# A change to a kernel

A Trainium2 kernel in Tile. Each change is traced through the code before it is run; then its result is given, and at the end why.

## The inputs

From the reference program:

~~~python
D_MODEL = 1024
BATCH = 1
SEQ = 1024
DEPTH = 1
CHUNK = 64
QBLK = 128
EPS = 1e-6
NEG = -1e30
SSM_WIDTH = D_MODEL
SSM_GROUP = 16
SSM_GROUPS = SSM_WIDTH // SSM_GROUP
SSM_STATE = 64
DT_MIN = 1e-3
DT_MAX = 1e-1
N_HEADS = 8
HEAD_DIM = 128
N_KV_HEADS = 2
Q_PER_KV = N_HEADS // N_KV_HEADS
ATT_WIDTH = N_HEADS * HEAD_DIM
KV_WIDTH = N_KV_HEADS * HEAD_DIM
IDX_HEADS = 16
IDX_DIM = 64
TOPK_MAX = 256
ROPE_THETA = 500000.0
ATT_ROT = HEAD_DIM // 4
IDX_ROT = IDX_DIM // 4
FFN_HIDDEN = -(-8 * D_MODEL // (3 * 256)) * 256
SPLIT_SIZES = (SSM_WIDTH, ATT_WIDTH, KV_WIDTH, KV_WIDTH, IDX_HEADS * IDX_DIM, IDX_DIM, IDX_HEADS, D_MODEL, D_MODEL)
IN_WIDTH = SSM_WIDTH + ATT_WIDTH + 2 * KV_WIDTH + IDX_HEADS * IDX_DIM + IDX_DIM + IDX_HEADS + 2 * D_MODEL
kernel_name = 'hybrid_s5_dsa_gated_block'
_drawn_inputs = setup_inputs
def setup_inputs(seed: int = 0) -> dict:
    key = jax.random.key(seed)
    ks = jax.random.split(key, 19)
    f32 = jnp.float32
    G, P, C = SSM_GROUPS, SSM_STATE, SSM_GROUP
    def nrm(k, shape, scale):
        return jax.random.normal(k, shape, f32) * scale
    x = nrm(ks[0], (BATCH, SEQ, D_MODEL), 1.0)
    norm1_g = 1.0 + nrm(ks[1], (DEPTH, D_MODEL), 0.02)
    w_in = nrm(ks[2], (DEPTH, D_MODEL, IN_WIDTH), D_MODEL ** -0.5)
    a_re = -0.5 * jnp.exp(nrm(ks[3], (DEPTH, G, P), 0.02))
    a_im = math.pi * jnp.arange(P, dtype=f32) + nrm(ks[4], (DEPTH, G, P), 0.02)
    log_dt = jax.random.uniform(ks[5], (DEPTH, G), f32, math.log(DT_MIN), math.log(DT_MAX))
    b_re = nrm(ks[6], (DEPTH, G, P, C), (2 * C) ** -0.5)
    b_im = nrm(ks[7], (DEPTH, G, P, C), (2 * C) ** -0.5)
    c_re = nrm(ks[8], (DEPTH, G, C, P), P ** -0.5)
    c_im = nrm(ks[9], (DEPTH, G, C, P), P ** -0.5)
    d_skip = nrm(ks[10], (DEPTH, G, C), 1.0)
    w_glu = nrm(ks[11], (DEPTH, SSM_WIDTH, SSM_WIDTH), SSM_WIDTH ** -0.5)
    w_branch_a = nrm(ks[12], (DEPTH, SSM_WIDTH, D_MODEL), SSM_WIDTH ** -0.5)
    w_branch_b = nrm(ks[13], (DEPTH, ATT_WIDTH, D_MODEL), ATT_WIDTH ** -0.5)
    w_out = nrm(ks[14], (DEPTH, D_MODEL, D_MODEL), D_MODEL ** -0.5)
    norm2_g = 1.0 + nrm(ks[15], (DEPTH, D_MODEL), 0.02)
    w_ffn_in = nrm(ks[16], (DEPTH, D_MODEL, 2 * FFN_HIDDEN), D_MODEL ** -0.5)
    w_ffn_out = nrm(ks[17], (DEPTH, FFN_HIDDEN, D_MODEL), FFN_HIDDEN ** -0.5)
    norm_f_g = 1.0 + nrm(ks[18], (D_MODEL,), 0.02)
    return {'x': x, 'norm1_g': norm1_g, 'w_in': w_in, 'a_re': a_re, 'a_im': a_im, 'log_dt': log_dt,
            'b_re': b_re, 'b_im': b_im, 'c_re': c_re, 'c_im': c_im, 'd_skip': d_skip, 'w_glu': w_glu,
            'w_branch_a': w_branch_a, 'w_branch_b': w_branch_b, 'w_out': w_out, 'norm2_g': norm2_g,
            'w_ffn_in': w_ffn_in, 'w_ffn_out': w_ffn_out, 'norm_f_g': norm_f_g}
def setup_inputs(seed=0):
    import zlib
    import numpy as np
    out = dict(_drawn_inputs(seed))
    spreads = {}
    factors = {'norm1_g': 5.656,
     'a_re': 8.0,
     'a_im': 2.877,
     'log_dt': 2.972,
     'b_re': 4.045,
     'b_im': 4.095,
     'c_re': 4.086,
     'c_im': 4.062,
     'norm2_g': 3.934,
     'norm_f_g': 2.908}
    for name, (base, spread) in spreads.items():
        noise = np.random.default_rng([zlib.crc32(name.encode()), seed]).standard_normal(out[name].shape)
        drawn = base * np.exp(spread * noise) if base else spread * noise
        out[name] = __import__('jax').numpy.asarray(drawn.astype(out[name].dtype))
    for name, factor in factors.items():
        out[name] = (out[name] * factor).astype(out[name].dtype)
    return out
~~~

## The kernel

This version passes the check below. Parts that the changes do not touch are left out, as marked.

~~~python
import math
from contextlib import ExitStack
import concourse.bass as bass
import concourse.tile as tile
from concourse import mybir
from concourse._compat import with_exitstack
F32 = mybir.dt.float32
F32R = mybir.dt.float32r
I32 = mybir.dt.int32
BF16 = mybir.dt.bfloat16
AF = mybir.ActivationFunctionType
OP = mybir.AluOpType
AX = mybir.AxisListType
PSUM = bass.MemoryType.PSUM
P = 128
D = 1024
L = 1024
KT = 8
# ... lines 19 to 24 stand in the diff
T_KI, T_V, T_U, T_Q, T_QI, T_GA, T_GB, T_GLU, T_BRA, T_BRB, T_OUT, T_FFN = (
    0, 3, 5, 13, 21, 29, 37, 45, 53, 61, 69, 77)
C2A, C2B = 0.0019352436065673828, 6.357301884918343e-08
I2PH, I2PL = 0.15911865234375, 3.629074853961356e-05
DBG = {}
@with_exitstack
def block_kernel(ctx, tc, xT, gv, wk, wfo, rope, s5s, s5b, s5c, ldt, dsk, cst, cm, out):
    nc = tc.nc
    V, S, G, PE, SP = nc.vector, nc.scalar, nc.gpsimd, nc.tensor, nc.sync
    def dbg(name, ap):
        if name in DBG:
            SP.dma_start(out=DBG[name], in_=ap)
    const = ctx.enter_context(tc.tile_pool(name="const", bufs=1))
    dram = ctx.enter_context(tc.tile_pool(name="dram", bufs=1, space=bass.MemoryType.DRAM))
    wp = ctx.enter_context(tc.tile_pool(name="wp", bufs=2))
    pg = ctx.enter_context(tc.tile_pool(name="pg", bufs=4, space=PSUM))
    px = ctx.enter_context(tc.tile_pool(name="px", bufs=4, space=PSUM))
    ident = const.tile([P, P], F32, name="ident")
    S.dma_start(out=ident, in_=cst[0])
    gvt = const.tile([P, 3, KT], F32, name="gvt")
    S.dma_start(out=gvt, in_=gv)
    ones = const.tile([P, 1], F32, name="ones")
    V.memset(ones, 1.0)
    def dm(eng, out, in_):
        eng.dma_start(out=out.bitcast(F32), in_=in_.bitcast(F32))
    def r32(ap):
        return ap.bitcast(F32)
    def load_w(t, kt=KT, src=None):
        raw = wp.tile([P, KT, P], F32, tag="raw", name="raw")
        SP.dma_start(out=raw[:, :kt], in_=wk[t] if src is None else src)
        hi = wp.tile([P, KT, P], F32R, tag="whi", name="whi")
        lo = wp.tile([P, KT, P], F32R, tag="wlo", name="wlo")
        S.copy(hi[:, :kt], raw[:, :kt])
        V.tensor_tensor(lo[:, :kt], raw[:, :kt], r32(hi[:, :kt]), op=OP.subtract)
        return hi, lo
    def rstd_bcast(pool, ss, dst, cols):
        n = (cols.stop - cols.start) // P
        sm = px.tile([P, 512], F32, tag="x", name="ssm")
        for j in range(n):
            PE.matmul(sm[:, j:j + 1], ss[:, cols.start + j * P:cols.start + (j + 1) * P], ones,
                      start=True, stop=True)
        v = pool.tile([P, 8], F32, tag="rs_v", name="rs_v")
        r = pool.tile([P, 8], F32, tag="rs_r", name="rs_r")
        t = pool.tile([P, 8], F32, tag="rs_t", name="rs_t")
        v, r, t = v[:, :n], r[:, :n], t[:, :n]
        V.tensor_scalar(v, sm[:, :n], 1.0 / D, EPS, op0=OP.mult, op1=OP.add)
        S.activation(t, v, AF.Sqrt)
        V.reciprocal(r, t)
        V.tensor_tensor(t, r, r, op=OP.mult)
# ... lines 74 to 84 stand in the diff
    for i in range(2, 8):
        off.append(off[-1] + P * (i + 1))
    mp = tc.alloc_tile_pool(name="mp", bufs=1)
    sc = mp.tile([P, off[-1]], F32, name="sc")
    seg = lambda i: sc[:, off[i - 2]:off[i - 1]]
# ... lines 90 to 110 stand in the diff
                V.tensor_scalar(xg, x, gvt[:, 0, k:k + 1], None, op0=OP.mult)
                S.copy(h_hi[:, k], xg)
                V.tensor_tensor(h_lo[:, k], xg, r32(h_hi[:, k]), op=OP.subtract)
                if k == 0:
                    G.tensor_tensor(ss, x, x, op=OP.mult)
# ... lines 116 to 123 stand in the diff
    qscr = dram.tile([KT, P, 8, 2, P], F32R, name="qscr")
# ... lines 125 to 132 stand in the diff
    wq = ip.tile([P, 6, 16], F32, name="wq")
    def split(hi, lo, src):
        S.copy(hi, src)
        V.tensor_tensor(lo, src, r32(hi), op=OP.subtract)
    def split_rb(hi, lo, ps, c):
        t = ep.tile([P, 512], F32, tag="et", name="et")[:, :c.stop - c.start]
        V.tensor_tensor(t, ps, rb[:, c], op=OP.mult)
# ... lines 140 to 150 stand in the diff
                PE.matmul(ps, hi[:, k], act[1][:, k, c], start=False, stop=False)
                PE.matmul(ps, lo[:, k], act[0][:, k, c], start=False, stop=(k == KT - 1))
            evac(c, ps)
    H = (h_hi, h_lo)
    def hilo(width=L):
        hi = ep.tile([P, L], F32R, tag="eh", name="eh")
        lo = ep.tile([P, L], F32R, tag="el", name="el")
        return hi[:, :width], lo[:, :width]
    def table(tag, k, c):
        t = rp.tile([P, 512], F32, tag=tag, name=tag)[:, :c.stop - c.start]
        S.dma_start(out=t, in_=rope[k, :, c])
        return t
    def job_ki(ws):
        ra = rp.tile([P, L], F32, tag="t3", name="ra")
        def evac(c, ps):
            c0, s0 = table("t0", 0, c), table("t1", 1, c)
            G.tensor_tensor(c0, c0, rb[:, c], op=OP.mult)
            G.tensor_tensor(s0, s0, rb[:, c], op=OP.mult)
            xs = rp.tile([P, 512], F32, tag="t4", name="xs")
            V.tensor_tensor(ra[:, c], ps, c0, op=OP.mult)
            for q in range(4):
                o = q ^ 1
                S.copy(xs[32 * q:32 * q + 32], ps[32 * o:32 * o + 32])
            V.tensor_tensor(xs, xs, s0, op=OP.mult)
            V.tensor_tensor(ra[:, c], ra[:, c], xs, op=OP.add)
        gemm(ws, H, evac)
        dbg("t0", ra)
        hi, lo = hilo()
        split(hi, lo, ra)
        for part, t, kk in ((0, hi, ki1), (1, lo, ki2)):
            dm(SP, kk[0:64], t[64:128])
            dm(SP, kk[64:128], t[64:128])
# ... lines 183 to 189 stand in the diff
            t = split_rb(hi[:, c], lo[:, c], ps, c)
            if j == 0:
# ... lines 192 to 198 stand in the diff
                dm(SP, kscr[part, 1, 32:48], t[112:128])
            else:
                dm(SP, kscr[part, 1, 48:128], t[0:80])
        if j == 0:
            S.activation(wq.rearrange("p i h -> p (i h)"), pw[:, :96], AF.Copy, scale=0.25)
    def rope2(x1, x2, c, s):
        n = x1.shape[1]
        t1 = rp.tile([P, 512], F32, tag="t4", name="t1")[:, :n]
        t2 = rp.tile([P, 512], F32, tag="t5", name="t2")[:, :n]
        V.tensor_tensor(t1, x2, s, op=OP.mult)
        G.tensor_tensor(t2, x1, s, op=OP.mult)
        V.tensor_tensor(x1, x1, c, op=OP.mult)
        V.tensor_tensor(x1, x1, t1, op=OP.subtract)
        G.tensor_tensor(x2, x2, c, op=OP.mult)
        V.tensor_tensor(x2, x2, t2, op=OP.add)
    QC = [slice(256, 640), slice(640, 1024)]
    def heads_job(base, b1, b2, tab, chunks, w, t0, put):
        def jobs(b):
            xt = rp.tile([P, L], F32, tag=("t2" if b == b1 else "t3"), name="xt")[:, :w]
            gemm(load_w(base + b), H, lambda c, ps: V.tensor_tensor(xt[:, c.start - t0:c.stop - t0], ps, rb[:, c], op=OP.mult), chunks)
            state[b] = xt
            if b == b2:
                for c in chunks:
                    o = slice(c.start - t0, c.stop - t0)
                    rope2(state[b1][:, o], state[b2][:, o], table("t0", tab, c), table("t1", tab + 1, c))
                for bb in (b1, b2):
                    hi, lo = hilo(w)
                    split(hi, lo, state[bb])
                    put(bb, hi, lo)
        def plain(b):
            hi, lo = hilo(w)
            gemm(load_w(base + b), H,
                 lambda c, ps: split_rb(hi[:, c.start - t0:c.stop - t0], lo[:, c.start - t0:c.stop - t0], ps, c), chunks)
# ... lines 232 to 235 left out
    def put_qi(b, hi, lo):
        for part, t in ((0, hi), (1, lo)):
            dm(SP, qiscr[part, 8 * b:8 * b + 8].rearrange("d h t -> (d h) t"), t)
    def put_q(b, hi, lo):
        for part, t in ((0, hi), (1, lo)):
            dm(SP, qscr[:, 16 * b:16 * b + 16, :, part, :].rearrange("i d h t -> (d h) i t"),
               t.rearrange("p (i t) -> p i t", i=8))
    def job_u(b):
        o = ep.tile([P, L], F32, tag="eh", name="uo")
        gemm(load_w(T_U + b), H,
             lambda c, ps: S.copy(o.rearrange("p (s c) -> p s c", s=8)[:, :, c.start // 8:c.stop // 8],
                                  ps.rearrange("p (c s) -> p s c", s=8)))
        ov = o.rearrange("p (s c) -> p s c", s=8)
        G.tensor_tensor(ov, ov, rb.rearrange("p (c s) -> p s c", s=8), op=OP.mult)
        SP.dma_start(out=uscr[b].rearrange("s r c -> r s c"), in_=o.rearrange("p (s c) -> p s c", s=8))
# ... lines 251 to 257 stand in the diff
        gemm(load_w(T_V + d), H, lambda c, ps: V.tensor_tensor(o[:, c], ps, rb[:, c], op=OP.mult))
        hi, lo = hilo()
        for c in range(2):
            pv = px.tile([P, 512], F32, tag="x", name="pv")
            for j in range(4):
                PE.transpose(pv[:, j * P:(j + 1) * P], o[:, (4 * c + j) * P:(4 * c + j + 1) * P], ident)
            split(hi[:, c * 512:(c + 1) * 512], lo[:, c * 512:(c + 1) * 512], pv)
        for part, t in ((0, hi), (1, lo)):
            dm(SP, vscr[part, :, :, d * P:(d + 1) * P].rearrange("k p d -> p k d"),
               t.rearrange("p (k d) -> p k d", k=8))
    def pieces(i):
# ... lines 269 to 271 left out
        return [slice(j * w, (j + 1) * w) for j in range(n)]
    def job_idx(h):
        st = ip.tile([P, 768], F32R, tag="st", name="st", bufs=2)
        dm(SP, st, qiscr[:, :, h].rearrange("a d t -> (a d) t"))
        for i in range(2, 8):
            for c in pieces(i):
                n = c.stop - c.start
                ps = px.tile([P, 512], F32, tag="x", name="ips")[:, :n]
                r = ip.tile([P, 512], F32, tag="r", name="r", bufs=3)[:, :n]
                q = st[:, (i - 2) * P:(i - 1) * P]
                PE.matmul(ps, q, ki1[:, c], start=True, stop=False)
                PE.matmul(ps, q, ki2[:, c], start=False, stop=True)
                S.activation(r, ps, AF.Relu, scale=0.125)
                V.scalar_tensor_tensor(seg(i)[:, c], r, wq[:, i - 2, h:h + 1], seg(i)[:, c],
                                       op0=OP.mult, op1=OP.add)
# ... lines 287 to 289 left out
    scp = tc.alloc_tile_pool(name="scp", bufs=1, side="right")
# ... lines 291 to 305 left out
    def s5_consts():
        with tc.tile_pool(name="sct", bufs=1, side="right") as tp:
            n_t = [0]
            def T():
                n_t[0] += 1
                return tp.tile([P, GR], F32, name=f"c{n_t[0]}")
# ... lines 312 to 343 left out
            dt, x, th = T(), T(), T()
# ... lines 345 to 411 left out
            rl, p8, rest = T(), T(), T()
# ... lines 413 to 421 left out
    def s5_half(b, hf, sp, U):
# ... lines 423 to 426 left out
        W = [P, 4, P]
        def T(tag, bufs=1):
            return sp.tile(W, F32, tag=tag, name=tag, bufs=bufs)
# ... lines 430 to 432 left out
        SP.dma_start(out=bb, in_=s5b[:, :, gs])
        SP.dma_start(out=cc, in_=s5c[:, :, gs])
# ... lines 435 to 446 left out
        pt = px.tile(W, F32, tag="x", name="s5t")
        for g in range(4):
            PE.transpose(pt[:, g], bt[:, g].rearrange("p s c -> p (s c)"), ident)
        S.copy(ba, pt)
        pk = px.tile(W, F32, tag="x", name="s5k")
        for g in range(4):
            PE.matmul(pk[:16, g], bt[:, g, 7], ct1[:, g, 0:8], start=True, stop=True)
        kt = sp.tile([16, 4, P], F32, tag="kt", name="kt")
        dd = sp.tile([16, 4, 16], F32, tag="dd", name="dd")
        V.tensor_tensor(dd, dk[:, gs, None].to_broadcast([16, 4, 16]),
                        ident[:16, None, :16].to_broadcast([16, 4, 16]), op=MU)
        S.copy(kt[:, :, 16:], pk[:16, :, 16:])
        V.tensor_tensor(kt[:, :, :16], pk[:16, :, :16], dd, op=AD)
        tp = toep[hf]
        for s_ in range(8):
            SP.dma_start(out=tp[16 * s_:16 * s_ + 16, :, 16 * s_:], in_=kt[:, :, :P - 16 * s_])
        yield
        t1, t2, t3 = T("t1"), T("t2"), T("t3")
        cb = cvec[:, None, :].to_broadcast(W)
        gt(t1, cb, qh[:, gs, None].to_broadcast(W), op=MU)
        gt(t2, cb, ql[:, gs, None].to_broadcast(W), op=MU)
        gt(t3, t1, t2, op=AD)
        V.tensor_scalar(t3, t3, MAGIC, MAGIC, op0=AD, op1=SU)
        gt(t1, t1, t3, op=SU)
        gt(t1, t1, t2, op=AD)
        sn, cs = T("sn"), T("cs")
        V.tensor_scalar(t1, t1, 0.5, -0.5, op0=OP.min, op1=OP.max)
        S.activation(t2, t1, AF.Abs)
        S.activation(sn, t1, AF.Sin, scale=tps)
        S.activation(cs, t2, AF.Sin, scale=-TWO_PI_S, bias=hpi)
        yield
# ... lines 478 to 484 stand in the diff
        gt(a1, a1, a2, op=SU)
        for g in range(4):
            V.tensor_tensor_scan(a1[:, g], r8[:, g0 + g:g0 + g + 1].to_broadcast([P, P]), a1[:, g], 0.0,
                                 op0=MU, op1=AD)
        V.tensor_tensor(a2[:64], a1[64:], sn[64:], op=MU)
        V.tensor_tensor(a2[64:], a1[:64], sn[:64], op=MU)
        gt(a1, a1, cs, op=MU)
        gt(a1, a1, a2, op=AD)
        yield
        py = px.tile(W, F32, tag="x", name="s5y")
        for g in range(4):
            PE.matmul(py[:, g], tp[:, g], U[:, hf * 4 + g], start=True, stop=False)
            PE.matmul(py[:, g, 1:], ct1[:, g, 1:9], a1[:, g, :P - 1], start=False, stop=True)
        ys = sp.tile(W, F32, tag="ys", name="ys")
        S.copy(ys, py)
        SP.dma_start(out=yscr[b][:, hf * 4:hf * 4 + 4], in_=ys)
        yield
    def s5_batch(b, sp):
        U = sp.tile([P, 8, P], F32, tag="U", name="U", bufs=1)
        SP.dma_start(out=U, in_=uscr[b].rearrange("s (ci g) c -> (s ci) g c", g=8))
        for hf in range(2):
            yield from s5_half(b, hf, sp, U)
    def topk():
        bits = tk.tile([P, 6], I32, name="bits")
        cand = tk.tile([P, 6], I32, name="cand")
# ... lines 510 to 539 stand in the diff
            V.tensor_scalar(cnt[:, i - 2:i - 1], cnt[:, i - 2:i - 1], -1.0, float(TOPK), op0=OP.mult, op1=OP.add)
            V.scalar_tensor_tensor(eq[:, :n], pre[:, :n], cnt[:, i - 2:i - 1], eq[:, :n],
                                   op0=OP.is_le, op1=OP.mult)
            V.scalar_tensor_tensor(x, x, -1.0, eq[:, :n], op0=OP.add, op1=OP.add)
# ... lines 544 to 551 stand in the diff
            V.tensor_tensor(t[:, c], t[:, c], sg[:, c], op=OP.mult)
# ... lines 553 to 560 stand in the diff
        gt_ = gate_in(0, m)
        def evac(c, ps):
            V.tensor_tensor(gt_[:, c], ps, gt_[:, c], op=OP.mult)
        gemm(load_w(T_BRA + m), ya, evac)
        SP.dma_start(out=mascr[m], in_=gt_)
    def attn(i, g, kk, vv, at, ob):
        nk = P * (i + 1)
        scale = 1.0 / math.sqrt(128.0)
        q = at.tile([P, 4, 2, P], F32R, tag="q", name="q", bufs=2)
        dm(SP, q, qscr[i, :, 4 * g:4 * g + 4])
        mask = cmz[:, P * (1 - i):] if i < 2 else seg(i)
# ... lines 572 to 578 stand in the diff
                PE.matmul(ps, q[:, h, 0], kk[:, 0, g, c], start=True, stop=False)
                PE.matmul(ps, q[:, h, 0], kk[:, 1, g, c], start=False, stop=False)
                PE.matmul(ps, q[:, h, 1], kk[:, 0, g, c], start=False, stop=True)
                V.tensor_tensor_reduce(p[:, c], ps, mask[:, c], scale=scale,
                                       scalar=(-3e38 if n == 0 else mx[:, h, n - 1:n]),
                                       op0=OP.add, op1=OP.max, accum_out=mx[:, h, n:n + 1])
            n = len(pc)
            V.tensor_scalar(mx[:, h, 2:3], mx[:, h, n - 1:n], -1.0, None, op0=OP.mult)
            S.activation(p[:, :nk], p[:, :nk], AF.Exp, bias=mx[:, h, 2:3], accum_out=mx[:, h, 3:4])
            V.reciprocal(mx[:, h, 3:4], mx[:, h, 3:4])
# ... lines 589 to 597 stand in the diff
            tl = at.tile([P, 512], F32R, tag="tl", name="tl", bufs=2)
            split(th, tl, pt)
            d = slice(g * P, (g + 1) * P)
            PE.matmul(po, vv[:, 0, kb, d], th, start=(kb == 0), stop=False)
            PE.matmul(po, vv[:, 0, kb, d], tl, start=False, stop=False)
# ... lines 603 to 614 stand in the diff
            V.tensor_tensor(gt_[:, c], gt_[:, c], ma[:, c], op=OP.add)
# ... lines 616 to 622 stand in the diff
            add_sq(x2[:, m, c], ss[:, c], m == 0)
        gemm(load_w(T_OUT + m), mg, evac)
    def add_sq(x, ss, first):
# ... lines 626 to 636 stand in the diff
        def evac(c, ps):
            V.tensor_tensor(sl[:, c], sl[:, c], ps, op=OP.mult)
            split(hi[:, c], lo[:, c], sl[:, c])
        gemm(load_w(T_FFN + FT + j), tiles, evac)
        return hi, lo
    def job_fout(m, k0, acts, x2, ss):
        n = len(acts)
        hi, lo = load_w(0, n, wfo[m][:, k0:k0 + n])
        for c in HALVES:
            ps = pg.tile([P, 512], F32, tag="g", name="g")
            for k in range(n):
                PE.matmul(ps, hi[:, k], acts[k][0][:, c], start=(k == 0), stop=False)
                PE.matmul(ps, hi[:, k], acts[k][1][:, c], start=False, stop=False)
                PE.matmul(ps, lo[:, k], acts[k][0][:, c], start=False, stop=(k == n - 1))
            V.tensor_tensor(x2[:, m, c], ps, x2[:, m, c], op=OP.add)
            if ss is not None:
                add_sq(x2[:, m, c], ss[:, c], m == 0)
    def drain(it):
# ... lines 655 to 675 stand in the diff
            yield from g
# ... lines 677 to 733 stand in the diff
    if "ao" in DBG:
        dm(SP, DBG["ao"][0], ob[0])
        dm(SP, DBG["ao"][1], ob[1])
    mgp = tc.alloc_tile_pool(name="mgp", bufs=1, side="right")
    mg = (mgp.tile([P, KT, L], F32R, name="mg_hi"), mgp.tile([P, KT, L], F32R, name="mg_lo"))
# ... lines 739 to 744 stand in the diff
    ss = xp2.tile([P, L], F32, name="ss2")
    rb = xp2.tile([P, L], F32, name="rb2")
    for m in range(8):
        job_out(m, mg, x2, ss)
    mgp.release()
# ... lines 750 to 758 stand in the diff
    k0 = 0
    for n in (6, 6, 5, 5):
        acts = [job_ffn(k0 + j, h2, act) for j in range(n)]
        for m in range(8):
# ... lines 763 to 777 stand in the diff
    f = np.float32
    a = {k: np.asarray(v) for k, v in inputs.items()}
    w = a["w_in"][0]
    C = _COLS
    d_k = lambda h, lo, hi: [C["k"] + h * 128 + d for d in range(lo, hi)]
    ki_order = list(range(8)) + list(range(16, 40)) + list(range(8, 16)) + list(range(40, 64))
    t0 = (d_k(0, 0, 16) + d_k(1, 0, 16) + d_k(0, 16, 32) + d_k(1, 16, 32) + [C["ki"] + d for d in ki_order])
# ... lines 785 to 788 left out
    cols = t0 + t1 + t2 + list(range(C["v"], C["v"] + 256))
    cols += [C["u"] + j for j in perm_u]
    cols += [C["q"] + h * 128 + d for d in range(128) for h in range(8)]
    cols += [C["qi"] + h * 64 + d for d in ki_order for h in range(16)]
    cols += list(range(C["ga"], C["ga"] + 1024)) + list(range(C["gb"], C["gb"] + 1024))
    pu = np.array(perm_u)
    mats = [w[:, cols], a["w_glu"][0][pu][:, pu], a["w_branch_a"][0][pu], a["w_branch_b"][0], a["w_out"][0],
            a["w_ffn_in"][0]]
    big = np.concatenate(mats, axis=1)
    nt = big.shape[1] // 128
    wk = np.ascontiguousarray(big.reshape(8, 128, nt, 128).transpose(2, 1, 0, 3))
    wfo = np.ascontiguousarray(a["w_ffn_out"][0].reshape(22, 128, 8, 128).transpose(2, 1, 0, 3))
    xT = np.ascontiguousarray(a["x"][0].T)
# ... lines 802 to 811 left out
    c0 = np.concatenate([ca, ca, ca, ca, ci, one, ci, one])
# ... lines 813 to 829 left out
    return dict(xT=xT, gv=gv, wk=wk, wfo=wfo, rope=rope, s5s=s5s, s5b=s5b, s5c=s5c, ldt=ldt, dsk=dsk,
                cst=cst, cm=cm)
# ... lines 832 to 844 left out
~~~

## The check

Each version is built for the chip and then run in the instruction-level simulator with its race detector on. The run must end, and the outputs must be finite and agree with the reference within bounds. A version can fail by a data race, a semaphore race, a deadlock, NaN or inf, wrong values, a read of memory that it has not written, or a refusal by the build. The simulator fills memory that was never written with NaN and refuses most reads of bytes that still belong to an earlier tile. Tile gives a tile its slot at its first write; tiles of one tag take their slots in the order in which the code first writes them, while other ready work may be reordered; a deadlock over slots is found when the kernel is built.

## Change 1, to the kernel above

~~~diff
--- before.py
+++ after.py
@@ -19,6 +19,9 @@
 EPS = 1e-6
 NEG = -1e30
 TOPK = 256
+NA = 4
+TINY = 2.0 ** -126
+SIGN = -(1 << 31)
 LIM = -4.9999996974480125e+29
 FFN = 2816
 FT = FFN // P
@@ -74,11 +77,13 @@
         V.tensor_tensor(t, t, v, op=OP.mult)
         V.tensor_scalar(t, t, -0.5, 1.5, op0=OP.mult, op1=OP.add)
         V.tensor_tensor(r, r, t, op=OP.mult)
-        bc = px.tile([P, 512], F32, tag="x", name="bc")
-        for j in range(n):
-            PE.matmul(bc[:, j * P:(j + 1) * P], r[:, j:j + 1].to_broadcast([P, P]), ident,
-                      start=True, stop=True)
-        S.copy(dst[:, cols], bc[:, :n * P])
+        for j0 in range(0, n, 4):
+            w = min(4, n - j0)
+            bc = px.tile([P, 512], F32, tag="x", name="bc")
+            for j in range(w):
+                PE.matmul(bc[:, j * P:(j + 1) * P], r[:, j0 + j:j0 + j + 1].to_broadcast([P, P]), ident,
+                          start=True, stop=True)
+            S.copy(dst[:, cols.start + j0 * P:cols.start + (j0 + w) * P], bc[:, :w * P])
     H0, H1 = slice(0, 512), slice(512, 1024)
     HALVES = [H0, H1]
     off = [0]
@@ -90,21 +95,18 @@
     cmz = mp.tile([P, 256], F32, name="cmz")
     V.memset(cmz[:, :P], 0.0)
     S.dma_start(out=cmz[:, P:], in_=cm)
-    G.memset(sc, 0.0)
-    for i in range(2, 8):
-        G.tensor_tensor(seg(i)[:, i * P:], seg(i)[:, i * P:], cmz[:, P:], op=OP.add)
     tk = tc.alloc_tile_pool(name="tk", bufs=1)
     hp = tc.alloc_tile_pool(name="hp", bufs=1)
     h_hi = hp.tile([P, KT, L], F32R, name="h_hi")
     h_lo = hp.tile([P, KT, L], F32R, name="h_lo")
-    rb = hp.tile([P, L], F32, name="rb")
+    rb = mp.tile([P, L], F32, name="rb")
     def head(first_w):
         with tc.tile_pool(name="xp", bufs=1, side="right") as xp:
             ss = xp.tile([P, L], F32, name="ss")
             ws = []
             for k in range(KT):
                 x = xp.tile([P, L], F32, tag="x", name="x", bufs=4)
-                (SP if k % 2 == 0 else S).dma_start(out=x, in_=xT[k * P:(k + 1) * P])
+                SP.dma_start(out=x, in_=xT[k * P:(k + 1) * P])
                 if k < len(first_w):
                     ws.append(load_w(first_w[k]))
                 xg = xp.tile([P, L], F32, tag="xg", name="xg", bufs=2)
@@ -116,8 +118,7 @@
                 else:
                     S.activation(x, x, AF.Square)
                     G.tensor_tensor(ss, ss, x, op=OP.add)
-            for c in HALVES:
-                rstd_bcast(xp, ss, rb, c)
+            rstd_bcast(xp, ss, rb, slice(0, L))
         return ws
     kscr = dram.tile([2, 2, P, L], F32R, name="kscr")
     vscr = dram.tile([2, KT, P, 256], F32R, name="vscr")
@@ -125,8 +126,10 @@
     qiscr = dram.tile([2, 64, 16, 768], F32R, name="qiscr")
     gscr = dram.tile([2, KT, P, L], F32, name="gscr")
     mascr = dram.tile([KT, P, L], F32, name="mascr")
+    oscr = dram.tile([2, P, 8, 5 * P], F32R, name="oscr")
     uscr = [dram.tile([8, P, P], F32, name=f"uscr{b}") for b in range(8)]
     yscr = [dram.tile([P, 8, P], F32, name=f"yscr{b}") for b in range(8)]
+    ep = tc.alloc_tile_pool(name="ep", bufs=2, side="right")
     ip = tc.alloc_tile_pool(name="ip", bufs=1, side="right")
     ki1 = ip.tile([P, L], F32R, name="ki1")
     ki2 = ip.tile([P, L], F32R, name="ki2")
@@ -140,11 +143,11 @@
         S.copy(hi, t)
         G.tensor_tensor(lo, t, r32(hi), op=OP.subtract)
         return t
-    def gemm(ws, act, evac, chunks=HALVES):
+    def gemm(ws, act, evac, chunks=HALVES, pool=None):
         hi, lo = ws
         for c in chunks:
             n = c.stop - c.start
-            full = pg.tile([P, 512], F32, tag="g", name="g")
+            full = px.tile([P, 512], F32, tag="x", name="gx") if pool else pg.tile([P, 512], F32, tag="g", name="g")
             ps = full[:, :n]
             for k in range(KT):
                 PE.matmul(ps, hi[:, k], act[0][:, k, c], start=(k == 0), stop=False)
@@ -183,7 +186,7 @@
             for q in range(2):
                 for h in range(2):
                     dm(SP, kscr[part, h, 16 * q:16 * q + 16], t[32 * q + 16 * h:32 * q + 16 * h + 16])
-    def job_kn(j, ws):
+    def job_kn(j, ws, pool=None):
         hi, lo = hilo()
         pw = px.tile([P, 512], F32, tag="x", name="pw") if j == 0 else None
         def evac(c, ps):
@@ -192,7 +195,7 @@
                 for i in range(max(2, c.start // P), c.stop // P):
                     PE.transpose(pw[:, (i - 2) * 16:(i - 1) * 16], t[:16, i * P - c.start:(i + 1) * P - c.start],
                                  ident[:16, :16])
-        gemm(ws, H, evac)
+        gemm(ws, H, evac, pool=pool)
         for part, t in ((0, hi), (1, lo)):
             if j == 0:
                 dm(SP, kscr[part, 0, 32:128], t[16:112])
@@ -251,7 +254,6 @@
     def job_gate(w, m):
         o = ep.tile([P, L], F32, tag="eh", name="go")
         gemm(load_w((T_GA, T_GB)[w] + m), H, lambda c, ps: S.copy(o[:, c], ps))
-        G.tensor_tensor(o, o, rb, op=OP.mult)
         SP.dma_start(out=gscr[w, m], in_=o)
     def job_v(d):
         o = ep.tile([P, L], F32, tag="eh", name="vo")
@@ -478,7 +480,7 @@
         pa = px.tile(W, F32, tag="x", name="s5a")
         for g in range(4):
             PE.matmul(pa[:, g], ba[:, g], U[:, hf * 4 + g], start=True, stop=True)
-        a1, a2 = T("a1", 2), T("a2", 2)
+        a1, a2 = T("a1", 2), T("a2")
         V.tensor_tensor(a1, pa, cs, op=MU)
         V.tensor_tensor(a2[:64], pa[64:], sn[64:], op=MU)
         V.tensor_tensor(a2[64:], pa[:64], sn[:64], op=MU)
@@ -510,30 +512,58 @@
         flip = tk.tile([P, 6], I32, name="flip")
         cnt = tk.tile([P, 6], F32, name="cnt")
         thr = tk.tile([P, 6], F32, name="thr")
+        nthr = tk.tile([P, NA], I32, name="nthr")
+        lim = tk.tile([P, 6], F32, name="lim")
         junk = tk.tile([P, L], BF16, name="junk")
+        junk2 = tk.tile([P, L], BF16, name="junk2")
         zero = tk.tile([P, 1], F32, name="zero")
         V.memset(zero, 0.0)
-        def count(t, op=OP.is_ge):
-            for i in range(2, 8):
-                n = P * (i + 1)
-                V.tensor_scalar(junk[:, :n], seg(i), t[:, i - 2:i - 1], None, op0=op, op1=OP.add,
-                                accum_out=cnt[:, i - 2:i - 1])
+        for i in range(2, 8):
+            V.memset(lim[:, i - 2:i - 1], 2 * TOPK - 0.5 - P * (i + 1) if i - 2 < NA else TOPK - 0.5)
+        def count_v(t, j):
+            n = P * (j + 3)
+            V.tensor_scalar(junk[:, :n], seg(j + 2), t[:, j:j + 1], None, op0=OP.is_ge, op1=OP.add,
+                            accum_out=cnt[:, j:j + 1])
         V.memset(thr, 0.0)
-        count(thr)
+        for j in range(6):
+            count_v(thr, j)
         V.tensor_scalar(bits, cnt, TOPK - 0.5, -1.0, op0=OP.is_lt, op1=OP.mult)
         yield
         for k in range(30, -1, -1):
             V.tensor_scalar(cand, bits, 1 << k, None, op0=OP.bitwise_xor)
-            count(cand.bitcast(F32))
-            V.tensor_scalar(flip, cnt, TOPK - 0.5, float(1 << k), op0=OP.is_ge, op1=OP.mult)
+            V.tensor_scalar(nthr, cand[:, :NA], SIGN, None, op0=OP.bitwise_xor)
+            for j in range(6):
+                n = P * (j + 3)
+                if j < NA:
+                    S.activation(junk2[:, :n], seg(j + 2), AF.Sign, bias=nthr.bitcast(F32)[:, j:j + 1],
+                                 accum_out=cnt[:, j:j + 1])
+                else:
+                    count_v(cand.bitcast(F32), j)
+            V.tensor_tensor(cnt, cnt, lim, op=OP.is_ge)
+            V.tensor_scalar(flip, cnt, float(1 << k), None, op0=OP.mult)
             V.tensor_tensor(bits, bits, flip, op=OP.bitwise_xor)
             yield
-        V.tensor_scalar(thr, bits.bitcast(F32), LIM, None, op0=OP.max)
+        t = bits.bitcast(F32)
+        V.tensor_scalar(cand, bits, 0x7FFFFFFF, None, op0=OP.bitwise_and)
+        V.tensor_scalar(thr, cand.bitcast(F32), 1.25 * 2.0 ** -24, None, op0=OP.mult)
+        V.tensor_tensor(thr, thr, t, op=OP.add)
+        for j in range(NA):
+            count_v(thr, j)
+        V.memset(cnt[:, NA:], 0.0)
+        V.tensor_scalar(cnt, cnt, TOPK - 0.5, None, op0=OP.is_ge)
+        V.tensor_tensor(thr, thr, t, op=OP.subtract)
+        V.tensor_tensor(thr, thr, cnt, op=OP.mult)
+        V.tensor_tensor(thr, thr, t, op=OP.add)
+        V.tensor_scalar(cand, thr.bitcast(I32), 0x7FFFFFFF, None, op0=OP.bitwise_and)
+        V.tensor_scalar(cnt, cand.bitcast(F32), TINY, None, op0=OP.is_ge)
+        V.tensor_tensor(thr, thr, cnt, op=OP.mult)
+        yield
+        V.tensor_scalar(thr, thr, LIM, None, op0=OP.max)
         for i in range(2, 8):
             n = P * (i + 1)
             x, t = seg(i), thr[:, i - 2:i - 1]
-            eq = cp.tile([P, L], F32, tag="c0", name="eq")
-            pre = cp.tile([P, L], F32, tag="c1", name="pre")
+            eq = ep.tile([P, L], F32, tag="eh", name="eq")
+            pre = ep.tile([P, L], F32, tag="el", name="pre")
             V.tensor_scalar(eq[:, :n], x, t, None, op0=OP.is_equal)
             V.tensor_tensor_scan(pre[:, :n], eq[:, :n], zero.to_broadcast([P, n]), 0.0, op0=OP.add, op1=OP.add)
             V.tensor_scalar(x, x, t, None, op0=OP.is_gt, op1=OP.add, accum_out=cnt[:, i - 2:i - 1])
@@ -544,8 +574,8 @@
             V.tensor_scalar(x, x, -NEG, None, op0=OP.mult)
             yield
     def job_glu(m, ya):
-        t = cp.tile([P, L], F32, tag="c0", name="yt")
-        sg = cp.tile([P, L], F32, tag="c1", name="sg")
+        t = ep.tile([P, L], F32, tag="eh", name="yt")
+        sg = ep.tile([P, L], F32, tag="el", name="sg")
         def evac(c, ps):
             S.activation(sg[:, c], ps, AF.Sigmoid)
             V.tensor_tensor(t[:, c], r32(y_hi[:, m, c]), r32(y_lo[:, m, c]), op=OP.add)
@@ -553,8 +583,9 @@
             split(ya[0][:, m, c], ya[1][:, m, c], t[:, c])
         gemm(load_w(T_GLU + m), (y_hi, y_lo), evac)
     def gate_in(w, m):
-        t = cp.tile([P, L], F32, tag="c0", name="gate")
+        t = ep.tile([P, L], F32, tag="eh", name="gate")
         SP.dma_start(out=t, in_=gscr[w, m])
+        G.tensor_tensor(t, t, rb, op=OP.mult)
         S.activation(t, t, AF.Sigmoid)
         return t
     def job_bra(m, ya):
@@ -572,7 +603,7 @@
         mx = at.tile([P, 4, 4], F32, tag="mx", name="mx", bufs=2)
         pr = []
         for h in range(4):
-            p = at.tile([P, L], F32, tag="p", name="p", bufs=8)
+            p = at.tile([P, L], F32, tag="p", name="p", bufs=6)
             pc = pieces(i)
             for n, c in enumerate(pc):
                 ps = px.tile([P, 512], F32, tag="x", name="sps")[:, :c.stop - c.start]
@@ -589,9 +620,9 @@
             V.tensor_scalar(p[:, :nk], p[:, :nk], mx[:, h, 3:4], None, op0=OP.mult)
             pr.append(p)
             yield
-        po = pg.tile([P, 512], F32, tag="g", name="po")
+        po = px.tile([P, 512], F32, tag="x", name="po")
         for kb in range(i + 1):
-            pt = pg.tile([P, 512], F32, tag="g", name="pt")
+            pt = px.tile([P, 512], F32, tag="x", name="pt")
             for h in range(4):
                 PE.transpose(pt[:, h * P:(h + 1) * P], pr[h][:, kb * P:(kb + 1) * P], ident)
             th = at.tile([P, 512], F32R, tag="th", name="th", bufs=2)
@@ -603,12 +634,20 @@
             PE.matmul(po, vv[:, 1, kb, d], th, start=False, stop=(kb == i))
             if kb % 2:
                 yield
-        split(ob[0][:, 4 * g:4 * g + 4, i * P:(i + 1) * P], ob[1][:, 4 * g:4 * g + 4, i * P:(i + 1) * P],
-              po.rearrange("p (h t) -> p h t", h=4))
+        ov = po.rearrange("p (h t) -> p h t", h=4)
+        if ob is None:
+            sh = at.tile([P, 512], F32R, tag="th", name="sh", bufs=2)
+            sl = at.tile([P, 512], F32R, tag="tl", name="sl", bufs=2)
+            split(sh, sl, po)
+            for part, t in ((0, sh), (1, sl)):
+                dm(SP, oscr[part, :, 4 * g:4 * g + 4, (i - 3) * P:(i - 2) * P],
+                   t.rearrange("p (h t) -> p h t", h=4))
+        else:
+            split(ob[0][:, 4 * g:4 * g + 4, i * P:(i + 1) * P], ob[1][:, 4 * g:4 * g + 4, i * P:(i + 1) * P], ov)
         yield
     def job_brb(m, ob, mg):
         gt_ = gate_in(1, m)
-        ma = cp.tile([P, L], F32, tag="c1", name="ma")
+        ma = ep.tile([P, L], F32, tag="el", name="ma")
         SP.dma_start(out=ma, in_=mascr[m])
         def evac(c, ps):
             V.tensor_tensor(gt_[:, c], ps, gt_[:, c], op=OP.mult)
@@ -616,7 +655,7 @@
             split(mg[0][:, m, c], mg[1][:, m, c], gt_[:, c])
         gemm(load_w(T_BRB + m), ob, evac)
     def job_out(m, mg, x2, ss):
-        xt = cp.tile([P, L], F32, tag="c0", name="xt")
+        xt = ep.tile([P, L], F32, tag="eh", name="xt")
         SP.dma_start(out=xt, in_=xT[m * P:(m + 1) * P])
         def evac(c, ps):
             V.tensor_tensor(x2[:, m, c], ps, xt[:, c], op=OP.add)
@@ -626,11 +665,11 @@
         if first:
             S.activation(ss, x, AF.Square)
         else:
-            sq = cp.tile([P, 512], F32, tag="sq", name="sq")
+            sq = ep.tile([P, 512], F32, tag="et", name="sq")
             S.activation(sq, x, AF.Square)
             V.tensor_tensor(ss, ss, sq, op=OP.add)
     def job_ffn(j, tiles, act):
-        sl = cp.tile([P, L], F32, tag="c0", name="sl")
+        sl = ep.tile([P, L], F32, tag="eh", name="sl")
         gemm(load_w(T_FFN + j), tiles, lambda c, ps: S.activation(sl[:, c], ps, AF.Silu))
         hi = act.tile([P, L], F32R, tag="ah", name="ah")
         lo = act.tile([P, L], F32R, tag="al", name="al")
@@ -655,21 +694,24 @@
         for _ in it:
             pass
     s5_consts()
-    ep = tc.alloc_tile_pool(name="ep", bufs=2, side="right")
     w0, w1 = head([T_KI, T_KI + 1])
-    s5_consts()
     rp = tc.alloc_tile_pool(name="rp", bufs=1, side="right")
     job_ki(w0)
     job_kn(0, w1)
-    job_kn(1, load_w(T_KI + 2))
+    job_kn(1, load_w(T_KI + 2), px)
     job_u(0)
     qi = heads_job(T_QI, 0, 4, 4, QC, 768, 256, put_qi)
     qq = heads_job(T_Q, 0, 1, 2, HALVES, L, 0, put_q)
     for j in qi[:2] + qq[:2]:
         j()
     rp.release()
+    s5_consts()
     sp = tc.alloc_tile_pool(name="sp", bufs=1, side="right")
-    main = qi[2:] + [lambda b=b: job_u(b) for b in range(1, 8)] + [lambda d=d: job_v(d) for d in range(2)] + qq[2:]
+    U_ = [lambda b=b: job_u(b) for b in range(8)]
+    rest = qi[2:] + qq[2:] + [lambda d=d: job_v(d) for d in range(2)]
+    main = []
+    for b in range(1, 8):
+        main += [U_[b]] + rest[2 * b - 2:2 * b]
     main += [lambda w=w, m=m: job_gate(w, m) for w in range(2) for m in range(8)]
     def chain(*gs):
         for g in gs:
@@ -677,57 +719,70 @@
     s5 = chain(*[s5_batch(b, sp) for b in range(8)])
     idx = chain(*[job_idx(h) for h in range(16)])
     tkg = topk()
+    G.memset(sc, 0.0)
+    for i in range(2, 8):
+        G.tensor_tensor(seg(i)[:, i * P:], seg(i)[:, i * P:], cmz[:, P:], op=OP.add)
+    def gelu_in():
+        for b in range(8):
+            yl = ep.tile([P, 8, P], F32, tag="eh", name="yl")
+            yg = ep.tile([P, P, 8], F32, tag="el", name="yg")
+            SP.dma_start(out=yl, in_=yscr[b].rearrange("(s co) g c -> (co g) s c", s=8))
+            S.activation(yg.rearrange("p c s -> p s c"), yl, AF.Gelu_apprx_tanh)
+            split(y_hi[:, b], y_lo[:, b], yg.rearrange("p c s -> p (c s)"))
+            yield
+    yp = None
     for j, f in enumerate(main):
         f()
-        if j >= 2:
-            next(s5, None)
-            next(s5, None)
-        if j >= 6:
-            next(idx, None)
-            next(idx, None)
-        if j >= 22:
+        for _ in range(3 if j % 3 else 2):
+            next(s5, None) if j >= 2 else None
+        for _ in range(2 + (j % 2)):
+            next(idx, None) if j >= 9 else None
+        if j >= 21:
             next(tkg, None)
-    drain(s5)
-    drain(idx)
-    dbg("sc", sc)
-    sp.release()
-    ep.release()
-    scp.release()
-    ip.release()
-    cp = tc.alloc_tile_pool(name="cp", bufs=2, side="right")
-    yp = tc.alloc_tile_pool(name="yp", bufs=1, side="right")
-    y_hi = yp.tile([P, KT, L], F32R, name="y_hi")
-    y_lo = yp.tile([P, KT, L], F32R, name="y_lo")
-    for b in range(8):
-        yl = cp.tile([P, 8, P], F32, tag="c0", name="yl")
-        yg = cp.tile([P, P, 8], F32, tag="c1", name="yg")
-        SP.dma_start(out=yl, in_=yscr[b].rearrange("(s co) g c -> (co g) s c", s=8))
-        S.activation(yg.rearrange("p c s -> p s c"), yl, AF.Gelu_apprx_tanh)
-        ygf = yg.rearrange("p c s -> p (c s)")
-        split(y_hi[:, b], y_lo[:, b], ygf)
+            next(tkg, None) if j % 2 else None
+        if j == 28:
+            drain(s5)
+            drain(idx)
+            sp.release()
+            scp.release()
+            ip.release()
+            yp = tc.alloc_tile_pool(name="yp", bufs=1, side="right")
+            y_hi = yp.tile([P, KT, L], F32R, name="y_hi")
+            y_lo = yp.tile([P, KT, L], F32R, name="y_lo")
+            gel = gelu_in()
+        if j > 28:
+            next(gel, None)
+    drain(gel)
     hp.release()
     yap = tc.alloc_tile_pool(name="yap", bufs=1)
     ya = (yap.tile([P, KT, L], F32R, name="ya_hi"), yap.tile([P, KT, L], F32R, name="ya_lo"))
     for m in range(8):
         job_glu(m, ya)
         next(tkg, None)
+        next(tkg, None) if m % 2 else None
+    drain(tkg)
     yp.release()
-    for m in range(8):
-        job_bra(m, ya)
-        next(tkg, None)
-    drain(tkg)
-    dbg("mask", sc)
-    yap.release()
-    tk.release()
-    op_ = tc.alloc_tile_pool(name="op", bufs=1)
-    ob = (op_.tile([P, 8, L], F32R, name="o_hi"), op_.tile([P, 8, L], F32R, name="o_lo"))
     at = tc.alloc_tile_pool(name="at", bufs=1, side="right")
     kk = at.tile([P, 2, 2, L], F32R, name="kk")
     vv = at.tile([P, 2, KT, 256], F32R, name="vv")
     for part in range(2):
         dm(SP, kk[:, part], kscr[part].rearrange("h d t -> d h t"))
         dm(SP, vv[:, part], vscr[part].rearrange("k p d -> p k d"))
-    for i in range(8):
+    spilled = (7, 6, 5, 4, 3)
+    early = chain(*[attn(i, g, kk, vv, at, None) for i in spilled for g in range(2)])
+    for m in range(8):
+        job_bra(m, ya)
+        for _ in range(10):
+            next(early, None)
+    drain(early)
+    yap.release()
+    op_ = tc.alloc_tile_pool(name="op", bufs=1)
+    ob = (op_.tile([P, 8, L], F32R, name="o_hi"), op_.tile([P, 8, L], F32R, name="o_lo"))
+    i0 = min(spilled)
+    for part in range(2):
+        for h in range(0, 8, 4):
+            dm(SP, ob[part][:, h:h + 4, i0 * P:], oscr[part, :, h:h + 4])
+    for i in (2, 1, 0):
         for g in range(2):
             drain(attn(i, g, kk, vv, at, ob))
     at.release()
@@ -739,6 +794,7 @@
     for m in range(8):
         job_brb(m, ob, mg)
     op_.release()
+    tk.release()
     mp.release()
     xp2 = tc.alloc_tile_pool(name="xp2", bufs=1)
     x2 = xp2.tile([P, KT, L], F32, name="x2")
@@ -750,9 +806,9 @@
     h2p = tc.alloc_tile_pool(name="h2p", bufs=1)
     h2 = (h2p.tile([P, KT, L], F32R, name="h2_hi"), h2p.tile([P, KT, L], F32R, name="h2_lo"))
     for c in HALVES:
-        rstd_bcast(cp, ss, rb, c)
+        rstd_bcast(ep, ss, rb, c)
         for k in range(KT):
-            t = cp.tile([P, 512], F32, tag="sq", name="nt")
+            t = ep.tile([P, 512], F32, tag="et", name="nt")
             V.scalar_tensor_tensor(t, x2[:, k, c], gvt[:, 1, k:k + 1], rb[:, c], op0=OP.mult, op1=OP.mult)
             split(h2[0][:, k, c], h2[1][:, k, c], t)
     act = tc.alloc_tile_pool(name="act", bufs=7, side="right")
@@ -763,15 +819,15 @@
             job_fout(m, k0, acts, x2, ss if k0 + n == FT else None)
         k0 += n
     for c in HALVES:
-        rstd_bcast(cp, ss, rb, c)
+        rstd_bcast(ep, ss, rb, c)
         for k in range(KT):
-            t = cp.tile([P, 512], F32, tag="sq", name="nt")
+            t = ep.tile([P, 512], F32, tag="et", name="nt")
             V.scalar_tensor_tensor(t, x2[:, k, c], gvt[:, 2, k:k + 1], rb[:, c], op0=OP.mult, op1=OP.mult)
             SP.dma_start(out=out[k * P:(k + 1) * P, c], in_=t)
     act.release()
     h2p.release()
     xp2.release()
-    cp.release()
+    ep.release()
 _COLS = {"u": 0, "q": 1024, "k": 2048, "v": 2304, "qi": 2560, "ki": 3584, "wi": 3648, "ga": 3664, "gb": 4688}
 def lay_out(inputs):
     import numpy as np
~~~

### Trace

1. The diff in order.
- New constants `NA`, `TINY`, `SIGN`.
- `rstd_bcast` splits its broadcast into banks of four columns; `head` calls it once over `slice(0, L)`.
- `sc` is initialised later. `rb` moves from `hp` to `mp`. The x loads all go on SP.
- New DRAM `oscr`. `ep` is allocated before `ip` and takes over the tags of `cp`.
- `gemm` may take px banks, used by `job_kn(1)`.
- The `rb` multiply moves from `job_gate` to `gate_in`. Tag `a2` has one buffer.
- `topk` counts four segments on ScalarE with Sign, then corrects the threshold.
- `attn` puts `po` and `pt` in px, uses six `p` buffers, and spills through `oscr`.
- The main list, the releases, the gelu and the early attention are re-ordered.

2. `rstd_bcast` with n=8: `sm[:, 0:8]` fits one bank and `v, r, t` are [P,8]. At j0=0, w=4, columns 0:512 go to `dst[:, 0:512]`. At j0=4, `r[:, 4..7]` goes to `dst[:, 512:1024]`. Each `bc` is one 2 KiB bank, and every group starts and stops alone, so a cleared bit costs no partial sum.

3. Does `rb` live long enough? It is in `mp`, released after `job_brb`. `gate_in` reads it late through the closure, and `rb = xp2.tile(...)` runs after the last `gate_in`. The gate is stored raw and multiplied before the Sigmoid, by per-token values along the free axis, as before.

4. Pool order. Left: mp, tk, hp, then yap in place of hp, then op_, released as op_, tk, mp. Right: ep, ip, scp, then rp or sp; at j=28 sp, scp, ip go and yp comes, then at, mgp, act, and ep last. Each release takes the top. The tiles of `tk` were already made after those of `hp`, so a late tile in `mp` is the same use.

5. Main list: seven groups of `U_[b]` plus two of the 14 `rest` jobs make 21, then 16 gates: j=0..36. U_b runs at j=3(b-1). s5 has 8 yields per batch. Nexts total 3 at j=2, 5 at 3, 8 at 4, 11 at 5, so batch 1 opens at j=5 after U_1 at 0. Batch 7 needs next 57: 51 by j=20, 59 by j=23, with U_7 at 18. No batch reads an unwritten `uscr`.

6. Does `job_idx` read qiscr too early? Head h needs all eight b blocks. The six remaining qi jobs are at j=1,2,4,5,7,8, and idx starts at j=9. The `sc` memset and mask add precede the loop, so the accumulation starts from written bytes.

7. Does `topk` read an unfinished `sc`? The yield lines of `job_idx` are left out. Nexts: 30 for j=9..20, 3 more at j=21, hence 33 before the first tkg step. The passing code gave 32 over j=6..21 and 2 at 22. With the same yields for each of 16 heads, the count is a multiple of 16; 16 or 32 are both covered by 33, and 48 would have broken the earlier code.

8. Gelu: `gel` appears at j=28, with eight nexts for j=29..36. `yscr` is complete by `drain(s5)`, and `hp` is released only after the gates. The `eh` and `el` tiles of topk's tail, glu and gelu are each finished between yields, so two slots cannot lock.

9. Sign count. The sum is gt−lt = 2gt+eq−n, against `lim` = 511.5−n. With eq=0 this asks gt ≥ 256. Is it wrong when the candidate equals the 256th value? gt=255, eq=1 gives 511, rejected, so the search ends one ulp low. The correction adds |t|·1.25·2^-24, which is 0.625 to 1.25 ulp and rounds to the next float, also at a negative power of two. A VectorE count ≥ 256 then accepts it. If ties made the search accept the value itself, the next float counts fewer and t stays.

10. Columns 4 and 5: `cnt[:, NA:]` becomes 0, then is_ge gives 0, so `thr` = t. Subnormal thresholds become 0 through `TINY`. Candidates always have one exponent bit cleared by k=23, and the count there is n, so no NaN candidate is kept. Rows have at least 257 unmasked keys, so `LIM` does not bite.

11. Operands: `SIGN` and `0x7FFFFFFF` are immediates of bitwise ops on int32. The Trainium skill's page on DVE scalar operands says that in raw-bit mode an immediate is a raw 32-bit pattern. Earlier immediates were powers of two, so 0x7FFFFFFF is the first one fp32 cannot hold; this is the residual risk. `accum_out` is F32 over ±1 outputs, so sums up to 768 are exact. `junk2` is ScalarE's alone.

12. Early attention. `drain(tkg)` ends the mask before it. `po` takes a px slot at its first write, after pt of kb=0, and the pts rotate through the other three; `job_bra` uses only pg. Yields for i=7..3 are 9,8,8,7,7, doubled 78, under 80 nexts. Six `p` slots: four held, two ahead, and the seventh waits for the earlier unit's transposes, already issued.

13. `oscr`: i=7 writes columns 512:640 and i=3 writes 0:128, heads 4g:4g+4. The read fills `ob[..., 384:]`, 640 wide, for both halves of the heads. i=2,1,0 fill 0:384. Every byte has a writer. Tile orders the DMAs by tile, as completion on the queue alone would not.

14. Space with `at` and `yap`, in bytes: const 640, wp 24576, mp 16896+1024+4096=22016, tk 256+4096=4352, yap 65536. ep is 16384+4096+192=20672. at is q 8192, mx 128, p 24576, th and tl 8192, kk 16384, vv 16384 = 73856. The sum is 211648. The Trainium skill's SBUF page leaves about 208 KiB, so about 1,200 bytes remain. With yp and hp or yap it is 203328. In the s5 phase growth is 2048+64+192−2048 = 256; sp and scp are partly left out, so that total cannot be formed.

15. `a2` single: one half's `a2` is read by `gt` before the next half's first write, which only waits. `job_kn(1)` in px holds one bank at a time. In the FFN phase ep equals the old cp in size.

16. Weighing: no certain fault was found. The riskiest new access is the Sign-based threshold with its mask immediates, closed by the one-ulp recount `count_ge`; next is the margin of about 1,200 bytes, closed by the sum of step 14. The forecast is that the version passes.

Verdict before the run: it passes the check (chance of passing: 80 in 100).

### Result

The version passed the check.

## Why change 1 passed

A near version produced NaN or inf:

~~~text
NonfiniteError: uscr1_99 has 131072 nan elements, 100%
~~~

From that version to this one (the hunks that bear on the fault; 8 others are left out):

~~~diff
--- before.py
+++ after.py
@@ -676,5 +708,9 @@
     s5_consts()
     sp = tc.alloc_tile_pool(name="sp", bufs=1, side="right")
-    main = qi[2:] + [lambda b=b: job_u(b) for b in range(1, 8)] + [lambda d=d: job_v(d) for d in range(2)] + qq[2:]
+    U_ = [lambda b=b: job_u(b) for b in range(8)]
+    rest = qi[2:] + qq[2:] + [lambda d=d: job_v(d) for d in range(2)]
+    main = []
+    for b in range(1, 8):
+        main += [U_[b]] + rest[2 * b - 2:2 * b]
     main += [lambda w=w, m=m: job_gate(w, m) for w in range(2) for m in range(8)]
     def chain(*gs):
@@ -698,14 +734,11 @@
     for j, f in enumerate(main):
         f()
-        if j >= 2:
-            next(s5, None)
-            next(s5, None)
-            if j % 3:
-                next(s5, None)
-        if j >= 6:
-            next(idx, None)
-            next(idx, None)
-        if j >= 22:
+        for _ in range(3 if j % 3 else 2):
+            next(s5, None) if j >= 2 else None
+        for _ in range(2 + (j % 2)):
+            next(idx, None) if j >= 9 else None
+        if j >= 21:
             next(tkg, None)
+            next(tkg, None) if j % 2 else None
         if j == 28:
             drain(s5)
~~~

The easiest place to break was the hand-made order of `main` against the `s5` steps. Tile orders accesses by the code as written, so `s5_batch(b)` must issue its load of `uscr[b]` after `job_u(b)` has written it.

The four printed yields per half make eight per batch, so batch 1 opens at next 9. The near version built `main = qi[2:] + [lambda b=b: job_u(b) for b in range(1, 8)] + ...`. With six jobs in `qi[2:]`, `job_u(1)` ran at j=6. Its rate of three nexts, or two when j divides by 3, gave 3, 5, 8 and 11 after j=2, 3, 4 and 5. Next 9 therefore fell at j=5, and `SP.dma_start(out=U, in_=uscr[b]...)` read a tensor that no instruction had written.

The message fits: 131072 = 8·128·128 elements of `uscr1`, 100% NaN. The kernel before the change took two nexts per job, so next 9 fell at j=6, after that j's `f()`.

The change keeps the fast rate but uses `main += [U_[b]] + rest[2 * b - 2:2 * b]`, which puts U_b at j=3(b-1). U_1 runs at j=0, and U_7 at j=18 against next 57 at j=23. The six `qi` jobs end at j=8, before `if j >= 9` starts `idx`.

The rule comes from the code's issue order and the checker's NaN fill.

The trace in hindsight. Step 5 decided it. Its counts of 3, 5, 8, 11, then 51 and 59 recount correctly, and it found the order that the near version broke. Step 16 nevertheless ranked the Sign threshold and the space margin as riskiest and left this order out.

Step 10 is false in "the count there is n". That holds for a row that starts at `bits` = -1 and has had no bit cleared before k=23. A row starting at 0 with all earlier bits rejected has candidate 2^-126 at k=23, and it counts only the values at or above that.

Step 16 names a recount `count_ge`, which the code does not have: the recount is `count_v(thr, j)`.

Step 7 rested on left-out yield lines of `job_idx`, and step 5 assumed no hidden yield in `s5_half`.

The pass settles that the pools fit, and for the simulator that the 0x7FFFFFFF immediates give results within bounds. It does not settle the immediates for the chip, which was not run.

To carry over. When a change reorders or speeds up interleaved generators that pass data through DRAM scratch, count the step at which each consumer opens and compare it with the job index that writes its tensor, for every batch and the first one above all.
